# A change to a kernel

A Trainium2 kernel in Tile. Each change is traced through the code before it is run; then its result is given, and at the end why.

## The inputs

From the reference program:

~~~python
D_MODEL = 1024
BATCH = 1
SEQ = 512
DEPTH = 2
CHUNK = 64
MIX_WIDTH = D_MODEL
SSM_WIDTH = MIX_WIDTH // 2
SSM_GROUP_CH = 16
SSM_GROUPS = SSM_WIDTH // SSM_GROUP_CH
SSM_STATE = 64
DT_MIN = 1e-3
DT_MAX = 1e-1
ATTN_WIDTH = MIX_WIDTH - SSM_WIDTH
HEAD_DIM = 64
N_HEADS = ATTN_WIDTH // HEAD_DIM
Q_BLOCK = 128
IN_WIDTH = SSM_WIDTH + 3 * ATTN_WIDTH + N_HEADS
PEER_HEADS = 8
PEER_N_KEYS = 128
PEER_EXPERTS = PEER_N_KEYS * PEER_N_KEYS
PEER_TOPK = 16
PEER_QUERY_DIM = 128
PEER_HALF = PEER_QUERY_DIM // 2
PEER_BLOCK = 128
RMS_EPS = 1e-6
kernel_name = "hybrid_s5_fox_peer_trunk"
~~~

The reference program's inputs, by name, type and shape:

~~~text
x: float32 [1, 512, 1024]
norm1_g: float32 [2, 1024]
w_in: float32 [2, 1024, 2056]
ssm_lambda_re: float32 [2, 32, 64]
ssm_lambda_im: float32 [2, 32, 64]
ssm_log_dt: float32 [2, 32]
ssm_b_re: float32 [2, 32, 64, 16]
ssm_b_im: float32 [2, 32, 64, 16]
ssm_c_re: float32 [2, 32, 16, 64]
ssm_c_im: float32 [2, 32, 16, 64]
ssm_d: float32 [2, 32, 16]
ssm_w_glu: float32 [2, 512, 512]
ssm_b_glu: float32 [2, 512]
fox_b_f: float32 [2, 8]
g_ssm_out: float32 [2, 512]
g_attn_out: float32 [2, 512]
w_o: float32 [2, 1024, 1024]
norm2_g: float32 [2, 1024]
peer_w_q: float32 [2, 1024, 1024]
peer_keys: float32 [2, 8, 2, 128, 64]
peer_u: float32 [2, 16384, 1024]
peer_v: float32 [2, 16384, 1024]
norm_f: float32 [1024]
~~~

## The kernel

This version passes the check below.

~~~python
import math
from contextlib import ExitStack
import concourse.bass as bass
import concourse.tile as tile
from concourse import mybir
from concourse._compat import with_exitstack
F32 = mybir.dt.float32
F32R = mybir.dt.float32r
BF = mybir.dt.bfloat16
I32 = mybir.dt.int32
U32 = mybir.dt.uint32
AF = mybir.ActivationFunctionType
OP = mybir.AluOpType
AX = mybir.AxisListType
PSUM = bass.MemoryType.PSUM
DRAM = bass.MemoryType.DRAM
L, S, D = 2, 512, 1024
TB = S // 128
KD = D // 128
NPR = 16
NT = 384
NTB = NT // 128
NBLK = 128
NAHEAD = 96
GLAG = 2
STB, TMB = 1, 1
AHEAD = 100
EPS = 1e-6
NEG = -3.0e38
C_GS, C_GA, C_BG = 0, 4, 8
NCOL = 12
class Net:
    def __init__(s, ctx, tc, a):
        s.tc, s.nc, s.a = tc, tc.nc, a
        s.keep = ctx.enter_context(tc.tile_pool(name="keep", bufs=1))
        s.sb = s.keep
        s.dr = ctx.enter_context(tc.tile_pool(name="dr", bufs=1, space=DRAM))
        s.n = 0
        s.flip = 0
    def t(s, tag, shape, dt=F32, bufs=1):
        s.n += 1
        return s.sb.tile([128] + list(shape), dt, name=f"{tag}_{s.n}", tag=tag, bufs=bufs)
    def phase(s, name):
        net = s
        class P:
            def __enter__(self):
                net.n += 1
                self.outer = net.sb
                self.pool = net.tc.tile_pool(name=f"{name}_{net.n}", bufs=1, reuse_waits="tile")
                net.sb = self.pool.__enter__()
                return net.sb
            def __exit__(self, *e):
                net.sb = self.outer
                return self.pool.__exit__(*e)
        return P()
    def k(s, tag, shape, dt=F32, bufs=1):
        s.n += 1
        return s.keep.tile([128] + list(shape), dt, name=f"{tag}_{s.n}", tag=tag, bufs=bufs)
    def tm(s, tag, shape, dt=F32, bufs=1):
        s.n += 1
        return s.mix.tile([128] + list(shape), dt, name=f"{tag}_{s.n}", tag=tag, bufs=bufs)
    def psum(s, name):
        net = s
        class P:
            def __enter__(self):
                net.n += 1
                self.pool = net.tc.tile_pool(name=f"{name}_{net.n}", bufs=1, space=PSUM, reuse_waits="tile")
                net.ps = self.pool.__enter__()
            def __exit__(self, *e):
                return self.pool.__exit__(*e)
        return P()
    BANKS = dict(pj=4, p5=2, pt=2, pa=2, pb=6)
    def p(s, tag):
        s.n += 1
        return s.ps.tile([128, 512], F32, name=f"{tag}_{s.n}", tag=tag, bufs=s.BANKS[tag])
    def evac(s, out, in_):
        s.flip ^= 1
        if s.flip:
            s.nc.scalar.activation(out, in_, AF.Copy)
        else:
            s.nc.vector.tensor_copy(out, in_)
    def consts(s):
        nc, a = s.nc, s.a
        io = s.t("io", [128])
        nc.gpsimd.iota(io, pattern=[[1, 128]], base=0, channel_multiplier=0,
                       allow_small_or_imprecise_dtypes=True)
        rel = s.t("rel", [128])
        nc.gpsimd.iota(rel, pattern=[[1, 128]], base=0, channel_multiplier=-1,
                       allow_small_or_imprecise_dtypes=True)
        s.iota = io
        s.ident = s.t("ident", [128])
        nc.vector.tensor_scalar(s.ident, rel, 0.0, None, op0=OP.is_equal)
        s.identb = s.t("identb", [128], BF)
        nc.vector.tensor_copy(s.identb, s.ident)
        s.maskb = s.t("maskb", [128], BF)
        nc.vector.tensor_scalar(s.maskb, rel, 0.0, -1.0e30, op0=OP.is_gt, op1=OP.mult)
        s.ones = s.t("ones", [8])
        nc.vector.memset(s.ones, 1.0)
        s.half = s.t("half", [2])
        nc.vector.memset(s.half, 0.0)
        nc.vector.memset(s.half[0:64, 0:1], 1.0)
        nc.vector.memset(s.half[64:128, 1:2], 1.0)
        s.nhalf = s.t("nhalf", [2])
        nc.vector.tensor_scalar(s.nhalf, s.half, -1.0, None, op0=OP.mult)
        s.r4 = s.t("r4", [L, NPR])
        s.wi = 0
        s.cols = s.t("cols", [L, NCOL])
        nc.sync.dma_start(s.cols, a["cols"])
        s.fb = s.t("fb", [L])
        nc.sync.dma_start(s.fb[0:8], a["fox_b"])
    def load_x(s):
        s.h = s.k("h", [TB, D])
        xr = s.a["x"].rearrange("(b p) d -> p b d", p=128)
        for b in range(TB):
            s.nc.sync.dma_start(s.h[:, b], xr[:, b])
    def wload(s, src, shape):
        raw = s.k("raw", [1024], bufs=5)
        v = s.view(raw, shape)
        s.nc.sync.dma_start(v, src)
        return raw, shape
    def wsplit(s, w, pool=False):
        raw, shape = w
        hi = s.k("hi", [1024], F32R, bufs=3)
        lo = s.k("lo", [1024], F32R, bufs=3)
        eng = s.nc.gpsimd if pool else s.nc.vector
        with s.tc.high_priority(offset=AHEAD):
            s.nc.scalar.activation(hi, raw, AF.Copy)
            ins = eng.tensor_tensor(lo, raw, hi, op=OP.subtract)
        if pool:
            s.pace = ins
        return s.view(hi, shape), s.view(lo, shape)
    @staticmethod
    def view(x, shape):
        if len(shape) == 2:
            return x.rearrange("p (a b) -> p a b", a=shape[0])
        return x
    def stream(s, specs, depth=2, ahead=3):
        raws, out = {}, {}
        n = len(specs)
        def fetch(i):
            for k in range(i, min(i + ahead, n)):
                if k not in raws:
                    raws[k] = s.wload(*specs[k][:2])
            for k in range(i, min(i + depth, n)):
                if k not in out:
                    out[k] = s.wsplit(raws[k], specs[k][2] if len(specs[k]) > 2 else False)
        for i in range(n):
            fetch(i)
            yield out.pop(i)
    def mm3(s, ps, lh, ll, rh, rl, start, stop):
        mm = s.nc.tensor.matmul
        mm(ps, lh, rh, start=start, stop=False)
        mm(ps, lh, rl, start=False, stop=False)
        mm(ps, ll, rh, start=False, stop=stop)
    def rstd(s, ssq, n, width):
        nc = s.nc
        m = s.k("rs_m", [16], bufs=4)[:, :n]
        nc.vector.tensor_scalar(m, ssq, 1.0 / width, EPS, op0=OP.mult, op1=OP.add)
        q = s.k("rs_q", [16], bufs=4)[:, :n]
        nc.scalar.activation(q, m, AF.Sqrt)
        r = s.k("rs_r", [16], bufs=4)[:, :n]
        nc.vector.reciprocal(r, q)
        return r
    def norm_T(s, gain, gb, xt, xb, pt):
        nc = s.nc
        nc.scalar.dma_start(gb, bass.AP(tensor=gain.tensor, offset=gain.offset + s.l * D, ap=[[0, 128], [1, D]]))
        x1 = s.k("x1", [KD, S], F32R)
        x2 = s.k("x2", [KD, S], F32R)
        for b in range(TB):
            ts = slice(b * 128, (b + 1) * 128)
            ssq = s.k("ssq", [16], bufs=4)
            xn = s.t(xt[b % len(xt)], [D], bufs=xb)
            nc.scalar.activation(xn, s.h[:, b], AF.Square, accum_out=ssq[:, 0:1])
            r = s.rstd(ssq[:, 0:1], 1, D)
            nc.vector.scalar_tensor_tensor(xn, s.h[:, b], r, gb, op0=OP.mult, op1=OP.mult)
            for q in range(2):
                p = s.p(pt)
                for k in range(4):
                    nc.tensor.transpose(p[:, k * 128:(k + 1) * 128], xn[:, (4 * q + k) * 128:(4 * q + k + 1) * 128],
                                        s.ident)
                pk = p.rearrange("p (k t) -> p k t", k=4)
                nc.scalar.activation(x1[:, 4 * q:4 * q + 4, ts], pk, AF.Copy)
                nc.vector.tensor_tensor(x2[:, 4 * q:4 * q + 4, ts], pk, x1[:, 4 * q:4 * q + 4, ts], op=OP.subtract)
        s.x1, s.x2 = x1, x2
        return xn
    def s5_prep(s, l, engs, ptag):
        nc, a = s.nc, s.a
        v = nc.vector
        scr = s.dr.tile([128, 7, NPR, 128], F32, name=f"s5p{l}", tag=f"s5p{l}")
        s.s5p[l] = scr
        sm = s.t("psm", [64, NPR])
        idx = [0]
        def new():
            idx[0] += 1
            return sm[:, idx[0] - 1]
        lr, li, dt = new(), new(), new()
        nc.sync.dma_start(lr, a["lam_re"][l])
        nc.sync.dma_start(li, a["lam_im"][l])
        ld = a["log_dt"]
        for g in range(2):
            nc.sync.dma_start(dt[g * 64:(g + 1) * 64],
                              bass.AP(tensor=ld.tensor, offset=ld.offset + l * 2 * NPR + g,
                                      ap=[[0, 64], [2, NPR]]))
        bc = s.t("pbc", [4, NPR, 16])
        for i, n in enumerate(("b_re", "b_im", "c_re", "c_im")):
            nc.sync.dma_start(bc[:, i], a[n][l])
        dsk = s.t("pdsk", [NPR])
        for j in range(4):
            nc.sync.dma_start(dsk[32 * j:32 * j + 32], a["d_skip"][l])
        nc.scalar.activation(dt, dt, AF.Exp)
        mag, th = new(), new()
        v.tensor_mul(mag, lr, dt)
        nc.scalar.activation(mag, mag, AF.Exp)
        v.tensor_mul(th, li, dt)
        M = 12582912.0
        P1, P2 = 6.28125, 0.0019350051879882812
        P3 = 2 * math.pi - P1 - P2
        def trig(shift):
            k, r = new(), new()
            v.tensor_scalar(k, th, 1.0 / (2 * math.pi), shift / (2 * math.pi), op0=OP.mult, op1=OP.add)
            v.tensor_scalar(k, k, M, M, op0=OP.add, op1=OP.subtract)
            v.scalar_tensor_tensor(r, k, -P1, th, op0=OP.mult, op1=OP.add)
            v.scalar_tensor_tensor(r, k, -P2, r, op0=OP.mult, op1=OP.add)
            v.scalar_tensor_tensor(r, k, -P3, r, op0=OP.mult, op1=OP.add)
            if shift:
                v.tensor_scalar(r, r, shift, None, op0=OP.add)
            v.tensor_scalar(r, r, math.pi, -math.pi, op0=OP.min, op1=OP.max)
            nc.scalar.activation(r, r, AF.Sin)
            return r
        si = trig(0.0)
        co = trig(math.pi / 2)
        t1, t2 = new(), new()
        v.tensor_mul(t1, si, si)
        v.tensor_mul(t2, co, co)
        v.tensor_add(t1, t1, t2)
        v.tensor_scalar(t1, t1, -0.5, 1.5, op0=OP.mult, op1=OP.add)
        v.tensor_mul(si, si, t1)
        v.tensor_mul(co, co, t1)
        def cmul(o, x, y):
            q1, q2 = new(), new()
            v.tensor_mul(q1, x[0], y[0])
            v.tensor_mul(q2, x[1], y[1])
            v.tensor_sub(o[0], q1, q2)
            v.tensor_mul(q1, x[0], y[1])
            v.tensor_mul(q2, x[1], y[0])
            v.tensor_add(o[1], q1, q2)
            idx[0] -= 2
            return o
        a1 = (new(), new())
        v.tensor_mul(a1[0], mag, co)
        v.tensor_mul(a1[1], mag, si)
        a2 = cmul((new(), new()), a1, a1)
        a3 = cmul((new(), new()), a2, a1)
        a4 = cmul((new(), new()), a2, a2)
        v.tensor_mul(t1, mag, mag)
        v.tensor_mul(s.r4[:, l], t1, t1)
        v.tensor_mul(t1, lr, lr)
        v.tensor_mul(t2, li, li)
        v.tensor_add(t1, t1, t2)
        v.reciprocal(t2, t1)
        nr, q = new(), new()
        v.tensor_scalar(nr, a1[0], -1.0, None, op0=OP.add)
        z = (new(), new())
        v.tensor_mul(q, nr, lr)
        v.tensor_mul(t1, a1[1], li)
        v.tensor_add(q, q, t1)
        v.tensor_mul(z[0], q, t2)
        v.tensor_mul(q, a1[1], lr)
        v.tensor_mul(t1, nr, li)
        v.tensor_sub(q, q, t1)
        v.tensor_mul(z[1], q, t2)
        e1 = cmul((new(), new()), (co, si), (co, si))
        pw = [cmul((new(), new()), e1, e1)]
        for _ in range(6):
            pw.append(cmul((new(), new()), pw[-1], pw[-1]))
        for qd in range(4):
            ps = slice(4 * qd, 4 * qd + 4)
            eng = engs[qd % len(engs)]
            E = s.t("pE", [2, 4, 128])
            T = s.t("pT", [2, 4, 128])
            eng.memset(E[:, 0, :, 0:1], 1.0)
            eng.memset(E[:, 1, :, 0:1], 0.0)
            n = 1
            for cur in pw:
                bcast = [c[:, ps, None].to_broadcast([128, 4, n]) for c in cur]
                x = [E[:, i, :, 0:n] for i in range(2)]
                o = [E[:, i, :, n:2 * n] for i in range(2)]
                tt = [T[:, i, :, 0:n] for i in range(2)]
                tt2 = [T[:, i, :, 64:64 + n] for i in range(2)]
                eng.tensor_tensor(tt[0], x[0], bcast[0], op=OP.mult)
                eng.tensor_tensor(tt[1], x[1], bcast[1], op=OP.mult)
                eng.tensor_tensor(tt2[0], x[0], bcast[1], op=OP.mult)
                eng.tensor_tensor(tt2[1], x[1], bcast[0], op=OP.mult)
                eng.tensor_tensor(o[0], tt[0], tt[1], op=OP.subtract)
                eng.tensor_tensor(o[1], tt2[0], tt2[1], op=OP.add)
                n *= 2
            nc.scalar.dma_start(scr[:, 0:2, ps], E)
            W = s.t("pW", [8, 4, 16])
            Pc = s.t("pT", [2, 4, 4, 16])
            b16 = lambda x: x[:, ps, None].to_broadcast([128, 4, 16])
            y = [bc[:, i, ps] for i in range(4)]
            def cm16(o0, o1, x, y0, y1, neg=False):
                w = s.wi = (s.wi + 1) % 2
                q1, q2, q3, q4 = (W[:, 4 * w + i] for i in range(4))
                v.tensor_mul(q1, b16(x[0]), y0)
                v.tensor_mul(q2, b16(x[1]), y1)
                v.tensor_mul(q3, b16(x[0]), y1)
                v.tensor_mul(q4, b16(x[1]), y0)
                v.tensor_sub(o0, q1, q2)
                if neg:
                    v.scalar_tensor_tensor(o1, q3, -1.0, q4, op0=OP.mult, op1=OP.subtract)
                else:
                    v.tensor_add(o1, q3, q4)
            P = [s.t(f"pP{i}", [4, 4, 2, 16]) for i in range(2)]
            bb = [Pc[:, i, :, 3] for i in range(2)]
            cm16(bb[0], bb[1], z, y[0], y[1])
            for j, ap in ((2, a1), (1, a2), (0, a3)):
                cm16(Pc[:, 0, :, j], Pc[:, 1, :, j], ap, bb[0], bb[1])
            def spread(o, x, m):
                v.tensor_tensor(o.rearrange("p r j g h -> p (r j) g h"),
                                x.rearrange("p r j h -> p (r j) h")[:, :, None, :].to_broadcast([128, 4 * m, 2, 16]),
                                s.half[:, None, :, None].to_broadcast([128, 4 * m, 2, 16]), op=OP.mult)
            for i in range(2):
                spread(P[i], Pc[:, i], 4)
            Cc = s.t("pT", [2, 4, 4, 16])
            for j, ap in enumerate((a1, a2, a3, a4)):
                cm16(Cc[:, 0, :, j], Cc[:, 1, :, j], ap, y[2], y[3], True)
            W2 = s.t("pE", [2, 4, 4, 2, 16])
            for i in range(2):
                spread(W2[:, i], Cc[:, i], 4)
            nc.scalar.dma_start(scr[:, 4:6, ps], W2.rearrange("p i r a b c -> p i r (a b c)"))
            Cb = s.t("pC", [2, 4, 2, 16])
            for i in range(2):
                v.tensor_tensor(Cb[:, i], y[2 + i][:, :, None, :].to_broadcast([128, 4, 2, 16]),
                                (s.half, s.nhalf)[i][:, None, :, None].to_broadcast([128, 4, 2, 16]), op=OP.mult)
            W1 = s.t("pT", [2, 4, 128])
            for i in range(2):
                p = s.p(ptag)
                for r in range(4):
                    nc.tensor.transpose(p[:, r * 128:(r + 1) * 128],
                                        P[i][:, r].rearrange("p a b c -> p (a b c)"), s.ident)
                s.evac(W1[:, i].rearrange("p a b -> p (a b)"), p)
            nc.scalar.dma_start(scr[:, 2:4, ps], W1)
            W3 = s.t("pW3", [4, 4, 32])
            nc.gpsimd.memset(W3, 0.0)
            kp = s.p(ptag)
            kv = kp[:, 0:128].rearrange("p (r c) -> p r c", r=4)
            for r in range(4):
                for i in range(2):
                    nc.tensor.matmul(kv[:, r], P[i][:, r].rearrange("p a b c -> p (a b c)"),
                                     Cb[:, i, r].rearrange("p a b -> p (a b)"), start=(i == 0), stop=(i == 1))
            v.tensor_copy(W3[:, :, 3], kv)
            for j in (2, 1, 0):
                for jj in range(j + 1):
                    src = 32 * (3 - j + jj)
                    v.tensor_copy(W3[32 * jj:32 * jj + 32, :, j], kv[src:src + 32])
            dg = s.t("pC", [4, 32])
            for j in range(4):
                pr = slice(32 * j, 32 * j + 32)
                v.tensor_mul(dg[pr], dsk[pr, ps, None].to_broadcast([32, 4, 32]),
                             s.ident[pr, None, 32 * j:32 * j + 32].to_broadcast([32, 4, 32]))
                v.tensor_add(W3[pr, :, j], W3[pr, :, j], dg[pr])
            nc.scalar.dma_start(scr[:, 6, ps], W3.rearrange("p r a b -> p r (a b)"))
            yield
    def mixer(s):
        nc, a, l = s.nc, s.a, s.l
        v = nc.vector
        qa = [s.t(f"q{i}", [2, S]) for i in range(4)]
        ka = None
        s.norm_T(a["norm1_g"], s.t("gt", [D]), ("k0", "k1", "k2", "k3"), 1, "pj")
        x1, x2 = s.x1, s.x2
        wv = a["w_in"][l].rearrange("(k p) c -> p k c", p=128)
        specs = [(wv[:, 2 * i:2 * i + 2, 0:512], [2, 512]) for i in range(4)]
        for cb in [16] + list(range(4, 12)):
            specs.append((wv[:, :, 128 * cb:128 * cb + 128], [8, 128]))
        specs += [(wv[:, 2 * i:2 * i + 2, 1536:2048], [2, 512]) for i in range(4)]
        ws = s.stream(specs)
        un = s.t("un", [NPR, 4, 32])
        pu = [s.p("pj") for _ in range(4)]
        for i in range(4):
            wh, wl = next(ws)
            for kk in range(2):
                k = 2 * i + kk
                for j in range(4):
                    s.mm3(pu[j], x1[:, k, j::4], x2[:, k, j::4], wh[:, kk], wl[:, kk], k == 0, k == 7)
        for j in range(4):
            s.evac(un[:, :, j], pu[j].rearrange("p (r c) -> p r c", r=NPR))
        if l == 0:
            with s.phase("prep"):
                list(s.s5_prep(0, (nc.vector, nc.gpsimd), "pt"))
        gT = s.t("gt", [4, 512])
        with s.phase("s5"):
            s.s5(un, gT)
            pf = s.p("pj")
            wh, wl = next(ws)
            for k in range(KD):
                s.mm3(pf, wh[:, k], wl[:, k], x1[:, k], x2[:, k], k == 0, k == 7)
            fz = s.t("fz", [2, S])
            f0, f1 = fz[0:8, 0], fz[0:8, 1]
            v.tensor_scalar(f0, pf[0:8], s.fb[0:8, l:l + 1], None, op0=OP.add)
            nc.scalar.activation(f1, f0, AF.Abs)
            nc.scalar.activation(f1, f1, AF.Exp, scale=-1.0)
            nc.scalar.activation(f1, f1, AF.Ln, bias=1.0)
            v.scalar_tensor_tensor(f0, f0, 0.0, f1, op0=OP.min, op1=OP.subtract)
            v.tensor_tensor_scan(f1, s.ones[0:8, 0:1].to_broadcast([8, S]), f0, 0.0, op0=OP.mult, op1=OP.add)
            v.tensor_scalar(f0, f1, -1.0, None, op0=OP.mult)
            ka = [s.tm(f"k{i}", [2, S]) for i in range(4)]
            for i in range(4):
                nc.gpsimd.memset(qa[i][64:66], 1.0)
                nc.gpsimd.memset(ka[i][64:66], 1.0)
                nc.scalar.dma_start(qa[i][64:65], f1[2 * i:2 * i + 2])
                nc.scalar.dma_start(ka[i][65:66], f0[2 * i:2 * i + 2])
            for cb in range(8):
                wh, wl = next(ws)
                p = s.p("pj")
                for k in range(KD):
                    s.mm3(p, wh[:, k], wl[:, k], x1[:, k], x2[:, k], k == 0, k == 7)
                for hh in range(2):
                    hd = 2 * (cb % 4) + hh
                    src = p[64 * hh:64 * hh + 64]
                    if cb < 4:
                        nc.scalar.activation(qa[hd // 2][0:64, hd % 2], src, AF.Copy, scale=0.125)
                    else:
                        v.tensor_copy(ka[hd // 2][0:64, hd % 2], src)
            vv = s.tm("v", [TB, 512])
            pv = [s.p("pj") for _ in range(4)]
            for i in range(4):
                wh, wl = next(ws)
                for kk in range(2):
                    k = 2 * i + kk
                    for b in range(4):
                        sl = slice(b * 128, b * 128 + 128)
                        s.mm3(pv[b], x1[:, k, sl], x2[:, k, sl], wh[:, kk], wl[:, kk], k == 0, k == 7)
            for b in range(4):
                s.evac(vv[:, b], pv[b])
            s.glu(gT)
        with s.phase("att"):
            op = s.out_proj()
            s.attention(qa, ka, vv, op)
            for _ in op:
                pass
    def s5(s, un, gT):
        nc, l = s.nc, s.l
        v = nc.vector
        scr = s.s5p[l]
        for qd in range(4):
            w = s.t("s1", [7, 512], bufs=2)
            nc.sync.dma_start(w.rearrange("p c (r x) -> p c r x", r=4), scr[:, :, 4 * qd:4 * qd + 4])
            pu = s.p("p5")
            for r in range(4):
                nc.tensor.transpose(pu[:, r * 128:(r + 1) * 128],
                                    un[:, 4 * qd + r].rearrange("p a b -> p (a b)"), s.ident)
            U = s.t("u", [512], bufs=2)
            nc.scalar.activation(U, pu, AF.Copy)
            pw = [s.p("p5"), s.p("p5")]
            for r in range(4):
                sl = slice(r * 128, r * 128 + 128)
                for i in range(2):
                    nc.tensor.matmul(pw[i][:, sl], w[:, 2 + i, sl], U[:, sl], start=True, stop=True)
            co, si = w[:, 0], w[:, 1]
            st = s.t("st", [2, 512], bufs=2)
            tmp = lambda: s.t("tm", [512], bufs=2)
            t0, t1 = tmp(), tmp()
            v.tensor_mul(st[:, 0], pw[0], co)
            v.tensor_mul(t0, pw[1], si)
            v.tensor_add(st[:, 0], st[:, 0], t0)
            v.tensor_mul(st[:, 1], pw[1], co)
            v.tensor_mul(t1, pw[0], si)
            v.tensor_sub(st[:, 1], st[:, 1], t1)
            for r in range(4):
                sl = slice(r * 128, r * 128 + 128)
                d0 = s.r4[:, l, 4 * qd + r:4 * qd + r + 1].to_broadcast([128, 128])
                for i in range(2):
                    v.tensor_tensor_scan(st[:, i, sl], d0, st[:, i, sl], 0.0, op0=OP.mult, op1=OP.add)
            ss = s.t("ss", [2, 4, 132], bufs=2)
            nc.gpsimd.memset(ss[:, :, :, 0:1], 0.0)
            o = [ss[:, i, :, 1:129] for i in range(2)]
            q4 = lambda x: x.rearrange("p (r c) -> p r c", r=4)
            t0, t1 = tmp(), tmp()
            v.tensor_mul(o[0], q4(st[:, 0]), q4(co))
            v.tensor_mul(t0, st[:, 1], si)
            v.tensor_sub(o[0], o[0], q4(t0))
            v.tensor_mul(o[1], q4(st[:, 1]), q4(co))
            v.tensor_mul(t1, st[:, 0], si)
            v.tensor_add(o[1], o[1], q4(t1))
            py = s.p("pt")
            for r in range(4):
                sl = slice(r * 128, r * 128 + 128)
                nc.tensor.matmul(py[:, sl], ss[:, 0, r, 0:128], w[:, 4, sl], start=True, stop=False)
                nc.tensor.matmul(py[:, sl], ss[:, 1, r, 0:128], w[:, 5, sl], start=False, stop=False)
                nc.tensor.matmul(py[:, sl], U[:, sl], w[:, 6, sl], start=False, stop=True)
            gn = s.t("tm", [4, 128], bufs=2)
            nc.scalar.activation(gn.rearrange("p j (r c) -> p r j c", r=4),
                                 py.rearrange("p (r j c) -> p r j c", r=4, j=4), AF.Gelu_apprx_tanh)
            pg = s.p("pt")
            for j in range(4):
                nc.tensor.transpose(pg[:, j * 128:(j + 1) * 128], gn[:, j], s.ident)
            s.evac(gT[:, qd].rearrange("p (c j) -> p j c", j=4), pg.rearrange("p (j c) -> p j c", j=4))
    def glu(s, gT):
        nc, a, l = s.nc, s.a, s.l
        wg = [s.wload(a["w_glu"][l].rearrange("(k p) c -> p k c", p=128)[:, 2 * i:2 * i + 2], [2, 512])[0]
              for i in range(2)]
        sg = s.t("s1", [4, 512], bufs=2)
        for c in range(4):
            p = s.p("pt")
            for k in range(4):
                nc.tensor.matmul(p, wg[k // 2][:, (k % 2) * 512 + c * 128:(k % 2) * 512 + c * 128 + 128],
                                 gT[:, k], start=(k == 0), stop=(k == 3))
            nc.scalar.activation(sg[:, c], p, AF.Sigmoid, bias=s.cols[:, l, C_BG + c:C_BG + c + 1])
        for c in range(4):
            nc.vector.tensor_mul(gT[:, c], gT[:, c], sg[:, c])
        sq = s.t("s1", [4, 512], bufs=2)
        nc.scalar.activation(sq, gT, AF.Square)
        p = s.p("pt")
        for b in range(TB):
            for c in range(4):
                nc.tensor.matmul(p[:, 8 * b:8 * b + 8], sq[:, c, b * 128:b * 128 + 128], s.ones,
                                 start=(c == 0), stop=(c == 3))
        r = s.rstd(p[:, 0:32:8], TB, 512)
        s.r_ssm = [r[:, b:b + 1] for b in range(TB)]
        s.m1 = s.k("x1", [KD, S], F32R)
        s.m2 = s.k("x2", [KD, S], F32R)
        for c in range(4):
            g = s.cols[:, l, C_GS + c:C_GS + c + 1]
            nc.scalar.activation(s.m1[:, c], gT[:, c], AF.Copy, scale=g)
            nc.vector.scalar_tensor_tensor(s.m2[:, c], gT[:, c], g, s.m1[:, c], op0=OP.mult, op1=OP.subtract)
    def attention(s, qa, ka, vv, op):
        nc, a, l = s.nc, s.a, s.l
        v = nc.vector
        ya = s.t("ya", [4, 512])
        for hp in range(4):
            po = s.p("pt")
            for hh in range(2):
                hd = 2 * hp + hh
                PT = s.t("pt", [4, 512], bufs=2)
                for qb in range(TB):
                    kl = (qb + 1) * 128
                    qs = slice(qb * 128, kl)
                    p = s.p("pj")
                    nc.tensor.matmul(p[:, :kl], qa[hp][0:66, hh, qs], ka[hp][0:66, hh, :kl], start=True, stop=False)
                    nc.tensor.matmul(p[:, qs], s.identb, s.maskb, start=False, stop=True)
                    st = s.t("ast", [4], bufs=8)
                    v.tensor_reduce(st[:, 0:1], p[:, :kl], AX.X, OP.max, negate=True)
                    P = s.t("p", [512], bufs=6)
                    nc.scalar.activation(P[:, :kl], p[:, :kl], AF.Exp, bias=st[:, 0:1], accum_out=st[:, 1:2])
                    v.reciprocal(st[:, 2:3], st[:, 1:2])
                    v.tensor_scalar(P[:, :kl], P[:, :kl], st[:, 2:3], None, op0=OP.mult)
                    pt = s.p("p5")
                    for kb in range(qb + 1):
                        nc.tensor.transpose(pt[:, kb * 128:(kb + 1) * 128], P[:, kb * 128:(kb + 1) * 128], s.ident)
                    s.evac(PT[:, 0:qb + 1, qs], pt[:, :kl].rearrange("p (a b) -> p a b", b=128))
                o = po[64 * hh:64 * hh + 64]
                for kb in range(TB):
                    nc.tensor.matmul(o[:, kb * 128:], vv[:, kb, hd * 64:hd * 64 + 64], PT[:, kb, kb * 128:],
                                     start=(kb == 0), stop=(kb == 3))
            s.evac(ya[:, hp], po)
            next(op)
            next(op)
        sq = s.t("pt", [4, 512], bufs=2)
        nc.scalar.activation(sq, ya, AF.Square)
        p = s.p("pj")
        for b in range(TB):
            for c in range(4):
                nc.tensor.matmul(p[:, 8 * b:8 * b + 8], sq[:, c, b * 128:b * 128 + 128], s.ones,
                                 start=(c == 0), stop=(c == 3))
        r = s.rstd(p[:, 0:32:8], TB, 512)
        s.r_att = [r[:, b:b + 1] for b in range(TB)]
        for c in range(4):
            g = s.cols[:, l, C_GA + c:C_GA + c + 1]
            nc.scalar.activation(s.m1[:, 4 + c], ya[:, c], AF.Copy, scale=g)
            nc.vector.scalar_tensor_tensor(s.m2[:, 4 + c], ya[:, c], g, s.m1[:, 4 + c],
                                           op0=OP.mult, op1=OP.subtract)
    def out_proj(s):
        nc, a, l = s.nc, s.a, s.l
        wo = a["w_o"][l].rearrange("(k p) c -> p k c", p=128)
        specs = [(wo[:, 2 * i:2 * i + 2, 512 * hf:512 * hf + 512], [2, 512])
                 for grp in range(2) for hf in range(2) for i in range(2 * grp, 2 * grp + 2)]
        ws = s.stream(specs)
        for grp in range(2):
            for hf in range(2):
                w = [next(ws) for _ in range(2)]
                for b in range(TB):
                    r = (s.r_att if grp else s.r_ssm)[b]
                    po = s.p("pt")
                    for i in range(4):
                        k = 4 * grp + i
                        x = [m[:, k, 128 * b:128 * b + 128] for m in (s.m1, s.m2)]
                        s.mm3(po, x[0], x[1], w[i // 2][0][:, i % 2], w[i // 2][1][:, i % 2], i == 0, i == 3)
                    hs = s.h[:, b, 512 * hf:512 * hf + 512]
                    nc.vector.scalar_tensor_tensor(hs, po, r, hs, op0=OP.mult, op1=OP.add)
                    yield
    def route(s):
        nc, a, l = s.nc, s.a, s.l
        keys = s.t("keys", [8, 128])
        nc.sync.dma_start(keys, a["keys"][l])
        wq = a["w_q"][l].rearrange("(k p) c -> p k c", p=128)
        ws = s.stream([(wq[:, :, 128 * i:128 * i + 128], [8, 128]) for i in range(8)])
        qT = s.t("t16", [8, S], bufs=2)
        for hd in range(8):
            wh, wl = next(ws)
            p = s.p("pb")
            for k in range(KD):
                s.mm3(p, wh[:, k], wl[:, k], s.x1[:, k], s.x2[:, k], k == 0, k == 7)
            s.evac(qT[:, hd], p)
        s.idT = s.t("idt", [3, NT])
        for b in (3, 0, 1, 2):
            s.route_block(b, qT, keys)
    def route_block(s, b, qT, keys):
        nc, l = s.nc, s.l
        v = nc.vector
        sc = s.t("t8", [16, 128], bufs=2)
        s4 = sc.rearrange("p (h s) n -> p h s n", s=2)
        for hf in range(2):
            ps = [s.p("pb") for _ in range(2)]
            for q in range(4):
                hd = 4 * hf + q
                for sd in range(2):
                    pr = slice(64 * sd, 64 * sd + 64)
                    nc.tensor.matmul(ps[sd][:, q * 128:(q + 1) * 128], qT[pr, hd, b * 128:b * 128 + 128],
                                     keys[pr, hd], start=True, stop=True)
            for sd in range(2):
                nc.scalar.activation(s4[:, 4 * hf:4 * hf + 4, sd], ps[sd].rearrange("p (a b) -> p a b", a=4), AF.Copy)
        w = s.t("small", [16, 128], bufs=2)
        cut = lambda i, n: w[:, i:i + n].rearrange("p a b -> p (a b)")
        lists = lambda x: x.rearrange("p (h s k) -> p h s k", h=8, s=2)
        picks = lambda x: x.rearrange("p (h k) -> p h k", h=8)
        sides = lambda x: x.rearrange("p (s h k) -> p s h k", s=2, h=8)
        tv = lists(cut(0, 2))
        ti = lists(cut(2, 2).bitcast(U32))
        for li in range(16):
            x = sc[:, li]
            o, oi = tv[:, li // 2, li % 2], ti[:, li // 2, li % 2]
            v.max(o[:, 0:8], x)
            v.max_index(oi[:, 0:8], o[:, 0:8], x)
            v.match_replace(x, o[:, 0:8], x, NEG)
            v.max(o[:, 8:16], x)
            v.max_index(oi[:, 8:16], o[:, 8:16], x)
        tf = lists(cut(4, 2))
        v.tensor_copy(tf, ti)
        cand = s.t("cand", [8, 80])
        v.tensor_tensor(cand[:, :, 0:16], tv[:, :, 0, 0:1].to_broadcast([128, 8, 16]), tv[:, :, 1], op=OP.add)
        v.tensor_tensor(cand[:, :, 16:72].rearrange("p h (a b) -> p h a b", b=8),
                        tv[:, :, 0, 1:8, None].to_broadcast([128, 8, 7, 8]),
                        tv[:, :, 1, None, 0:8].to_broadcast([128, 8, 7, 8]), op=OP.add)
        v.tensor_tensor(cand[:, :, 72:80], tv[:, :, 0, 8:16], tv[:, :, 1, 0:1].to_broadcast([128, 8, 8]), op=OP.add)
        bv = picks(cut(6, 1))
        bi = picks(cut(7, 1).bitcast(U32))
        for hd in range(8):
            x = cand[:, hd]
            v.max(bv[:, hd, 0:8], x)
            v.max_index(bi[:, hd, 0:8], bv[:, hd, 0:8], x)
            v.match_replace(x, bv[:, hd, 0:8], x, NEG)
            v.max(bv[:, hd, 8:16], x)
            v.max_index(bi[:, hd, 8:16], bv[:, hd, 8:16], x)
        ru, cu = cut(8, 1).bitcast(U32), cut(9, 1).bitcast(U32)
        rf, cf, t1, t2 = (cut(i, 1) for i in (10, 11, 12, 13))
        biu = cut(7, 1).bitcast(U32)
        v.tensor_scalar(ru, biu, 3, None, op0=OP.logical_shift_right)
        v.tensor_scalar(cu, biu, 7, None, op0=OP.bitwise_and)
        v.tensor_copy(rf, ru)
        v.tensor_copy(cf, cu)
        v.scalar_tensor_tensor(t1, rf, 9.0, cf, op0=OP.is_equal, op1=OP.mult)
        v.tensor_scalar(t2, rf, 1.0, 8.0, op0=OP.is_equal, op1=OP.mult)
        v.tensor_sub(cf, cf, t1)
        v.tensor_add(cf, cf, t2)
        v.tensor_scalar(rf, rf, -1.0, 0.0, op0=OP.add, op1=OP.max)
        v.tensor_add(rf, rf, t1)
        ii = sides(cut(12, 2))
        for sd, pick in enumerate((picks(rf), picks(cf))):
            oh = s.t("t8", [8, 16, 16], bufs=2)
            for hd in range(8):
                v.tensor_tensor(oh[:, hd], pick[:, hd, :, None].to_broadcast([128, 16, 16]),
                                s.iota[:, None, 0:16].to_broadcast([128, 16, 16]), op=OP.is_equal)
                nc.gpsimd.tensor_tensor(oh[:, hd], oh[:, hd],
                                        tf[:, hd, sd, None, :].to_broadcast([128, 16, 16]), op=OP.mult)
            v.tensor_reduce(ii[:, sd], oh, AX.X, OP.add)
        g = s.gate if b == 3 else cut(14, 1)
        g3 = picks(g)
        v.tensor_tensor(g3, bv, bv[:, :, 0:1].to_broadcast([128, 8, 16]), op=OP.subtract)
        nc.scalar.activation(g, g, AF.Exp)
        sm = cut(15, 1).rearrange("p (a h) -> p a h", h=8)
        v.tensor_reduce(sm[:, 0], g3, AX.X, OP.add)
        v.reciprocal(sm[:, 1], sm[:, 0])
        v.tensor_tensor(g3, g3, sm[:, 1, :, None].to_broadcast([128, 8, 16]), op=OP.mult)
        i0, i1 = (ii[:, q].rearrange("p h k -> p (h k)") for q in range(2))
        if b == 3:
            fi = cut(14, 1)
            v.scalar_tensor_tensor(fi, i0, 128.0, i1, op0=OP.mult, op1=OP.add)
            if l:
                v.tensor_scalar(fi, fi, float(l * NBLK * 128), None, op0=OP.add)
            v.tensor_copy(s.idx, fi)
        else:
            p = s.p("pb")
            nc.tensor.transpose(p[:, 0:128], i0, s.ident)
            nc.tensor.transpose(p[:, 128:256], i1, s.ident)
            nc.tensor.transpose(p[:, 256:384], g, s.ident)
            ts = slice(b * 128, b * 128 + 128)
            v.tensor_copy(s.idT[:, 0:2, ts], p[:, 0:256].rearrange("p (a b) -> p a b", a=2))
            v.tensor_copy(s.idT[:, 2, ts], p[:, 256:384])
    def gates(s):
        nc = s.nc
        v = nc.vector
        gd = s.dr.tile([NT // 32, 128, 128, 32], F32, name=f"gd{s.l}", tag="gd")
        idT = s.idT
        n2 = s.t("n2", [NT])
        v.tensor_scalar(n2, idT[:, 1], -1.0, None, op0=OP.mult)
        for tg in range(NT // 32):
            stg = s.t("t16", [128, 32], bufs=2)
            for e in range(4):
                t0 = tg * 32 + e * 8
                o2 = s.t("t8", [2, 8, 128], bufs=2)
                if e % 2:
                    v.tensor_tensor(o2[:, 0], s.iota[:, None, :].to_broadcast([128, 8, 128]),
                                    idT[:, 1, t0:t0 + 8, None].to_broadcast([128, 8, 128]), op=OP.is_equal)
                else:
                    for t in range(8):
                        nc.scalar.activation(o2[:, 0, t], s.iota, AF.Abs, bias=n2[:, t0 + t:t0 + t + 1])
                    nc.scalar.activation(o2[:, 0], o2[:, 0], AF.Relu, bias=1.0, scale=-1.0)
                for t in range(8):
                    v.tensor_scalar(o2[:, 1, t], s.iota, idT[:, 0, t0 + t:t0 + t + 1], idT[:, 2, t0 + t:t0 + t + 1],
                                    op0=OP.is_equal, op1=OP.mult)
                for f in range(2):
                    p = s.p("pb")
                    for t in range(4):
                        nc.tensor.matmul(p[:, t * 128:(t + 1) * 128], o2[:, 0, 4 * f + t], o2[:, 1, 4 * f + t],
                                         start=True, stop=True)
                    s.evac(stg[:, :, e * 8 + f * 4:e * 8 + f * 4 + 4].rearrange("p i t -> p t i"),
                           p.rearrange("p (t i) -> p t i", t=4))
            nc.scalar.dma_start(gd[tg], stg)
        s.gd = gd
    def u_stage(s, w, out):
        nc = s.nc
        wh, wl = w
        p = s.p("pa")
        for k in range(KD):
            s.mm3(p[:, :NT], wh[:, k], wl[:, k], s.x1[:, k, :NT], s.x2[:, k, :NT], k == 0, k == 7)
        nc.scalar.activation(out, p[:, :NT], AF.Gelu_apprx_tanh)
    def v_stage(s, w, act, gate, first, last):
        nc = s.nc
        v = nc.vector
        c = s.t("c", [1, NT], bufs=2)
        cc = s.t("cc", [2, NT], F32R, bufs=3)
        ch, cl = cc[:, 0], cc[:, 1]
        with s.tc.high_priority(offset=AHEAD):
            v.tensor_tensor(c[:, 0].rearrange("p (g t) -> p g t", t=32), act.rearrange("p (g t) -> p g t", t=32),
                            gate, op=OP.mult)
            nc.scalar.activation(ch, c[:, 0], AF.Copy)
            v.tensor_tensor(cl, c[:, 0], ch, op=OP.subtract)
        wh, wl = w
        for tb in range(NTB):
            sl = slice(tb * 128, tb * 128 + 128)
            for x, y, e in ((ch, wh, 0), (ch, wl, 1), (cl, wh, 2)):
                for hf in range(2):
                    nc.tensor.matmul(s.pv[tb][hf], x[:, sl], y[:, 512 * hf:512 * hf + 512],
                                     start=(first and e == 0), stop=(last and e == 2))
    def gather_step(s):
        nc, a = s.nc, s.a
        k = s.gk
        s.gk += 1
        if k < 128:
            r = [s.ga.tile([128, D], F32, name=f"{n}{s.l}_{k}", tag=n, bufs=GLAG + 1) for n in ("ru", "rv")]
            off = bass.IndirectOffsetOnAxis(ap=s.idx[:, k:k + 1], axis=0)
            with s.tc.issue_after(getattr(s.pace, "ins", s.pace)):
                for o, n in zip(r, ("u_flat", "v_flat")):
                    nc.gpsimd.indirect_dma_start(out=o, out_offset=None, in_=a[n], in_offset=off)
            s.grow[k] = r
        if 0 <= k - GLAG < 128:
            s.gather_sum(k - GLAG)
    def gather_sum(s, k):
        nc = s.nc
        v = nc.vector
        ru, rv = s.grow.pop(k)
        acc = s.h[:, 3]
        c = s.ga.tile([128, 4], F32, name=f"gc{s.l}_{k}", tag="gc", bufs=4)
        v.scalar_tensor_tensor(ru, ru, 1.0, s.hn, op0=OP.mult, op1=OP.mult, accum_out=c[:, 0:1])
        nc.scalar.activation(c[:, 1:2], c[:, 0:1], AF.Gelu_apprx_tanh)
        v.tensor_tensor(c[:, 2:3], c[:, 1:2], s.gate[:, k:k + 1], op=OP.mult)
        v.scalar_tensor_tensor(acc, rv, c[:, 2:3], acc, op0=OP.mult, op1=OP.add)
    def peer(s, prep_next):
        nc, a, l = s.nc, s.a, s.l
        s.ga = s.sb
        s.gk = 0
        s.grow = {}
        s.hn = s.t("hn", [D])
        s.idx = s.t("idx", [128], I32)
        s.gate = s.t("gate", [128])
        uT, vt = a["peer_uT"][l], a["peer_v"][l]
        uspec = lambda b: (uT[b].rearrange("p k e -> p (k e)"), [8, 128], b < NAHEAD)
        vspec = lambda b: (vt[128 * b:128 * b + 128], [1024], b % 4 == 0)
        M = NAHEAD
        order = []
        done = 0
        for i in range(NBLK - M):
            order.append(("u", M + i))
            upto = (i + 1) * M // (NBLK - M)
            order += [("v", j) for j in range(done, upto)]
            done = upto
            order.append(("v", M + i))
        specs = [uspec(b) for b in range(M)] + [(uspec if kd == "u" else vspec)(b) for kd, b in order]
        with s.phase("one"):
            gb = s.ga.tile([128, D], F32, name=f"gb{l}", tag="ru", bufs=GLAG + 1)
            xn = s.norm_T(a["norm2_g"], gb, ("t8",), 2, "pb")
            nc.gpsimd.tensor_copy(s.hn, xn)
            s.route()
            s.gates()
            ws = s.stream(specs, depth=2, ahead=4)
            ad = s.dr.tile([M, 128, NT], F32, name=f"ad{l}", tag="ad")
            for b in range(M):
                o = s.t("ao", [NT], bufs=3)
                s.u_stage(next(ws), o)
                nc.scalar.dma_start(ad[b], o)
                if b % 2:
                    s.gather_step()
        with s.phase("two"):
            s.pv = [[s.p("pb") for _ in range(2)] for _ in range(NTB)]
            G, A = {}, {}
            def gate_of(b):
                key = (b // 4, b < M)
                if key not in G:
                    g = s.t("g0" if b < M else "g1", [NT // 32, 4, 32], bufs=2)
                    q = b - b % 4
                    nc.scalar.dma_start(g, s.gd[:, :, q:q + 4].rearrange("g p i t -> p g i t"))
                    G[key] = g
                return G[key][:, :, b % 4]
            def act_of(b):
                if b >= M:
                    return A.pop(b)
                if b // 4 not in A:
                    t = s.t("ar", [4, NT], bufs=2)
                    q = b - b % 4
                    nc.scalar.dma_start(t, ad[q:q + 4].rearrange("b p t -> p b t"))
                    A[b // 4] = t
                return A[b // 4][:, b % 4]
            nv = 0
            prep = iter(())
            if prep_next:
                prep = s.s5_prep(l + 1, (nc.vector,), "pa")
            for i, (kd, b) in enumerate(order):
                w = next(ws)
                if kd == "u":
                    o = s.t("au", [NT], bufs=2)
                    s.u_stage(w, o)
                    A[b] = o
                else:
                    s.v_stage(w, act_of(b), gate_of(b), nv == 0, nv == NBLK - 1)
                    nv += 1
                if i % 2:
                    s.gather_step()
                if i % (len(order) // 5) == 10:
                    next(prep, None)
            while s.gk < 128 + GLAG:
                s.gather_step()
            list(prep)
            for tb in range(NTB):
                for hf in range(2):
                    hs = s.h[:, tb, 512 * hf:512 * hf + 512]
                    nc.vector.tensor_tensor(hs, s.pv[tb][hf], hs, op=OP.add)
    def final(s):
        nc, a = s.nc, s.a
        gb = s.t("gb", [D])
        nf = a["norm_f"]
        nc.scalar.dma_start(gb, bass.AP(tensor=nf.tensor, offset=nf.offset, ap=[[0, 128], [1, D]]))
        o = a["out"].rearrange("(b p) d -> p b d", p=128)
        for b in range(TB):
            ssq = s.k("ssq", [16], bufs=4)
            xn = s.t("xo", [D], bufs=4)
            nc.scalar.activation(xn, s.h[:, b], AF.Square, accum_out=ssq[:, 0:1])
            r = s.rstd(ssq[:, 0:1], 1, D)
            nc.vector.scalar_tensor_tensor(xn, s.h[:, b], r, gb, op0=OP.mult, op1=OP.mult)
            nc.sync.dma_start(o[:, b], xn)
def build(ctx, tc, a, layers=L, parts=("mix", "peer")):
    n = Net(ctx, tc, a)
    n.consts()
    n.load_x()
    n.s5p = {}
    n.l = 0
    for l in range(layers):
        n.l = l
        if "mix" in parts:
            with n.psum("pmix"), n.phase("mix") as n.mix:
                n.mixer()
        if "peer" in parts:
            with n.psum("ppeer"), n.phase("peer"):
                n.peer(l + 1 < layers)
    with n.phase("fin"):
        n.final()
    return n
def layout(inp):
    import numpy as np
    c = np.ascontiguousarray
    f = lambda n: np.asarray(inp[n])
    o = {}
    o["x"] = c(f("x").reshape(S, D))
    w = f("w_in")
    wp = np.zeros((L, D, 2176), w.dtype)
    wp[:, :, :w.shape[2]] = w
    o["w_in"] = wp
    def col(n, k):
        return f(n).reshape(L, k, 128).transpose(2, 0, 1)
    o["cols"] = c(np.concatenate([col("g_ssm_out", 4), col("g_attn_out", 4), col("ssm_b_glu", 4)], axis=2))
    o["fox_b"] = c(f("fox_b_f").T)
    st = lambda n: c(f(n).reshape(L, 16, 2, 64).transpose(0, 2, 3, 1).reshape(L, 128, 16))
    o["lam_re"], o["lam_im"] = st("ssm_lambda_re"), st("ssm_lambda_im")
    o["log_dt"] = c(f("ssm_log_dt"))
    sb = lambda n: c(f(n).reshape(L, 16, 2, 64, 16).transpose(0, 2, 3, 1, 4).reshape(L, 128, 16, 16))
    o["b_re"], o["b_im"] = sb("ssm_b_re"), sb("ssm_b_im")
    sc = lambda n: c(f(n).reshape(L, 16, 2, 16, 64).transpose(0, 2, 4, 1, 3).reshape(L, 128, 16, 16))
    o["c_re"], o["c_im"] = sc("ssm_c_re"), sc("ssm_c_im")
    o["d_skip"] = c(f("ssm_d").reshape(L, 16, 2, 16).transpose(0, 2, 3, 1).reshape(L, 32, 16))
    o["w_glu"], o["w_o"], o["w_q"] = c(f("ssm_w_glu")), c(f("w_o")), c(f("peer_w_q"))
    o["norm1_g"], o["norm2_g"] = c(f("norm1_g")), c(f("norm2_g"))
    o["keys"] = c(f("peer_keys").transpose(0, 2, 4, 1, 3).reshape(L, 128, 8, 128))
    o["peer_u"] = c(f("peer_u"))
    o["peer_uT"] = c(f("peer_u").reshape(L, 128, 128, 8, 128).transpose(0, 1, 4, 3, 2))
    o["peer_v"] = c(f("peer_v"))
    o["norm_f"] = c(f("norm_f"))
    return o
def views(a):
    a = dict(a)
    if "peer_u" in a:
        a["u_flat"] = a["peer_u"].rearrange("l e d -> (l e) d")
        a["v_flat"] = a["peer_v"].rearrange("l e d -> (l e) d")
    return a
def kernel(**inputs):
    import numpy as _np
    import concourse.bacc as _bacc
    from concourse.bass_utils import run_bass_kernel_spmd as _run
    nc = _bacc.Bacc("TRN2", target_bir_lowering=False, num_devices=1)
    arrays, a = {}, {}
    for name, arr in layout(inputs).items():
        arrays[f"in_{name}_dram"] = arr
        a[name] = nc.dram_tensor(f"in_{name}_dram", arr.shape, mybir.dt.from_np(arr.dtype), kind="ExternalInput").ap()
    a["out"] = nc.dram_tensor("out_0_dram", (S, D), F32, kind="ExternalOutput").ap()
    with tile.TileContext(nc, schedule_with_timeline_sim=True) as tc:
        with ExitStack() as ctx:
            build(ctx, tc, views(a))
    r = _run(nc, [arrays], core_ids=[0])
    return r.results[0]["out_0_dram"].reshape(1, S, D)
~~~

## The check

Each version is built for the chip and then run in the instruction-level simulator with its race detector on. The run must end, and the outputs must be finite and agree with the reference within bounds. A version can fail by a data race, a semaphore race, a deadlock, NaN or inf, wrong values, a read of memory that it has not written, or a refusal by the build. The simulator fills memory that was never written with NaN and refuses most reads of bytes that still belong to an earlier tile. Tile gives a tile its slot at its first write; tiles of one tag take their slots in the order in which the code first writes them, while other ready work may be reordered; a deadlock over slots is found when the kernel is built.

## Change 1, to the kernel above

~~~diff
--- before.py
+++ after.py
@@ -276,8 +276,8 @@
         for qd in range(4):
             ps = slice(4 * qd, 4 * qd + 4)
             eng = engs[qd % len(engs)]
-            E = s.t("pE", [2, 4, 128])
-            T = s.t("pT", [2, 4, 128])
+            E = s.t("pE", [2, 4, 128], bufs=len(engs))
+            T = s.t("pX", [2, 4, 128], bufs=len(engs))
             eng.memset(E[:, 0, :, 0:1], 1.0)
             eng.memset(E[:, 1, :, 0:1], 0.0)
             n = 1
@@ -325,7 +325,7 @@
             Cc = s.t("pT", [2, 4, 4, 16])
             for j, ap in enumerate((a1, a2, a3, a4)):
                 cm16(Cc[:, 0, :, j], Cc[:, 1, :, j], ap, y[2], y[3], True)
-            W2 = s.t("pE", [2, 4, 4, 2, 16])
+            W2 = s.t("pX", [2, 4, 4, 2, 16], bufs=len(engs))
             for i in range(2):
                 spread(W2[:, i], Cc[:, i], 4)
             nc.scalar.dma_start(scr[:, 4:6, ps], W2.rearrange("p i r a b c -> p i r (a b c)"))
@@ -385,25 +385,25 @@
                     s.mm3(pu[j], x1[:, k, j::4], x2[:, k, j::4], wh[:, kk], wl[:, kk], k == 0, k == 7)
         for j in range(4):
             s.evac(un[:, :, j], pu[j].rearrange("p (r c) -> p r c", r=NPR))
+        pf = s.p("pj")
+        wh, wl = next(ws)
+        for k in range(KD):
+            s.mm3(pf, wh[:, k], wl[:, k], x1[:, k], x2[:, k], k == 0, k == 7)
+        fz = s.t("gt", [2, S])
+        f0, f1 = fz[0:8, 0], fz[0:8, 1]
+        v.tensor_scalar(f0, pf[0:8], s.fb[0:8, l:l + 1], None, op0=OP.add)
+        nc.scalar.activation(f1, f0, AF.Abs)
+        nc.scalar.activation(f1, f1, AF.Exp, scale=-1.0)
+        nc.scalar.activation(f1, f1, AF.Ln, bias=1.0)
+        v.scalar_tensor_tensor(f0, f0, 0.0, f1, op0=OP.min, op1=OP.subtract)
+        v.tensor_tensor_scan(f1, s.ones[0:8, 0:1].to_broadcast([8, S]), f0, 0.0, op0=OP.mult, op1=OP.add)
+        v.tensor_scalar(f0, f1, -1.0, None, op0=OP.mult)
         if l == 0:
             with s.phase("prep"):
                 list(s.s5_prep(0, (nc.vector, nc.gpsimd), "pt"))
         gT = s.t("gt", [4, 512])
         with s.phase("s5"):
             s.s5(un, gT)
-            pf = s.p("pj")
-            wh, wl = next(ws)
-            for k in range(KD):
-                s.mm3(pf, wh[:, k], wl[:, k], x1[:, k], x2[:, k], k == 0, k == 7)
-            fz = s.t("fz", [2, S])
-            f0, f1 = fz[0:8, 0], fz[0:8, 1]
-            v.tensor_scalar(f0, pf[0:8], s.fb[0:8, l:l + 1], None, op0=OP.add)
-            nc.scalar.activation(f1, f0, AF.Abs)
-            nc.scalar.activation(f1, f1, AF.Exp, scale=-1.0)
-            nc.scalar.activation(f1, f1, AF.Ln, bias=1.0)
-            v.scalar_tensor_tensor(f0, f0, 0.0, f1, op0=OP.min, op1=OP.subtract)
-            v.tensor_tensor_scan(f1, s.ones[0:8, 0:1].to_broadcast([8, S]), f0, 0.0, op0=OP.mult, op1=OP.add)
-            v.tensor_scalar(f0, f1, -1.0, None, op0=OP.mult)
             ka = [s.tm(f"k{i}", [2, S]) for i in range(4)]
             for i in range(4):
                 nc.gpsimd.memset(qa[i][64:66], 1.0)
@@ -489,7 +489,7 @@
                 nc.tensor.matmul(py[:, sl], ss[:, 0, r, 0:128], w[:, 4, sl], start=True, stop=False)
                 nc.tensor.matmul(py[:, sl], ss[:, 1, r, 0:128], w[:, 5, sl], start=False, stop=False)
                 nc.tensor.matmul(py[:, sl], U[:, sl], w[:, 6, sl], start=False, stop=True)
-            gn = s.t("tm", [4, 128], bufs=2)
+            gn = s.t("gn", [4, 128])
             nc.scalar.activation(gn.rearrange("p j (r c) -> p r j c", r=4),
                                  py.rearrange("p (r j c) -> p r j c", r=4, j=4), AF.Gelu_apprx_tanh)
             pg = s.p("pt")
~~~

### Trace

1. The diff, hunk by hunk.
   - Hunk 1, `s5_prep`: `E` keeps tag `pE` but gets `bufs=len(engs)`. `T` leaves tag `pT` for a new tag `pX` with `bufs=len(engs)`.
   - Hunk 2, `s5_prep`: `W2` leaves `pE` for `pX`, same bufs.
   - Hunk 3, `mixer`: the forget-gate projection (`pf`, `next(ws)`, the f0/f1 chain) moves ahead of `prep` and `s5`. `fz` moves from the `s5` pool's tag `fz` to the `mix` pool's tag `gt` (one slot), shared with the gain tile and `gT`. The eight DMAs that read `f0` and `f1` stay after `s.s5(un, gT)`.
   - Hunk 4, `s5`: `gn` leaves tag `tm` for its own tag `gn`, one slot.

2. `pE` and `pX` in layer 0, two engines. First writes on `pX` run T(0), W2(0), T(1), W2(1), up to W2(3), over two slots. T(0) takes slot 0, W2(0) slot 1, T(1) slot 0, W2(1) slot 1. T(0) is last read by `eng.tensor_tensor(o[1], tt2[0], tt2[1], op=OP.add)` in its last doubling, which needs nothing later. W2(0) is released by `nc.scalar.dma_start(scr[:, 4:6, ps], W2...)`. Could T(1) be needed before W2(0) is written? W2(0) needs `Cc` from `pT`, and its chain runs through qd 0 only. No edge returns to T(1), so this costs overlap and makes no cycle. `E` has a tag to itself and is read by its own store.

3. The same tags in phase `two`, where `engs` is `(nc.vector,)`. One slot serves T(0), W2(0), T(1) in turn. T(0) ends before `Pc` is computed, W2(0) ends with its store, and only then comes T(1). The order is linear. `pT` now holds only `Pc`, `Cc` and `W1`. `Pc` ends in `spread(P[i], Pc[:, i], 4)` before `Cc` is written, and `Cc` ends in the second `spread` before `W1`.

4. Are the bytes written before they are read? In the last doubling n=64, `tt` covers 0:64 and `tt2` covers 64:128 of `T`. Each is written in the same trip. `E` grows from column 0, set by the two memsets. `W2` is written whole by the two `spread` calls. This closes.

5. Space, in bytes per partition. `keep`: raw 20480, hi 12288, lo 12288, h 16384, x1 16384, x2 16384, the small statistics tiles 1024, the constants about 2400; about 97632. Of about 212992 usable, 115360 remain.
   - `mix`: q 16384, gt 8192, k 16384, un 8192, v 8192 = 57344. `fz` is 4096 and `gT` 8192, so `gt` does not grow. 58016 remain.
   - `prep`: 4096 + 4096 + 64 + pE 8192 + pX 8192 + pT 4096 + pW 2048 + pP 4096 + pC 1024 + pW3 2048 = 37952. It fits.
   - `s5`: s1 28672, u 4096, st 8192, tm 4096, ss 8448, gn 2048 = 55552. It fits by 2464. Earlier it held `fz` 4096 in place of `gn` 2048, so this phase shrinks.
   - Phase `two`: the peer pool is 29824, leaving 85536. c 3072, cc 9216, g0, g1 and ar 36864, au 3072, prep 29760 with the new `pX` 4096: 81984. It fits by 3552, and it is smaller than phase `one` at 82944.

6. The moved projection. `pf` is the fifth `pj` tile after the four `pu`, so it takes the bank of `pu[0]`, freed by `s.evac(un[:, :, j], ...)`, which comes earlier in the code. `specs` puts cb=16 fifth, and `next(ws)` here is the fifth pull, so the weights match. The stream holds splits 4 and 5 against three `hi` slots. `x1` and `x2` are complete from `norm_T`. The matmuls start with k == 0 and stop with k == 7.

7. The gate chain. `f0` is written from `pf[0:8]` and `s.fb[0:8]`, `f1` by Abs, and the scan reads `s.ones`. Only partitions 0:8 are written and only they are read by the DMAs. The operands are unchanged, apart from the slot.

8. The `gt` tag: gain tile `gb`, then `fz`, then `gT`, one slot. `gb` ends at the last `scalar_tensor_tensor` of `norm_T`, so `fz` can start. The serious question is `gT`: its first write is the evac `gT[:, qd]` at qd=0 in `s5`, while `fz` is still to be read by `nc.scalar.dma_start(qa[i][64:65], f1[2 * i:2 * i + 2])` and `ka[i][65:66]`, later in the code. A tile is released only after all its accessors, so the evac must wait for those eight DMAs. No stale read can result. The remaining danger is a slot deadlock.

9. Do the DMAs depend on `gT`? They need `f0` and `f1` (step 7) and the memsets of `qa[i][64:66]` and `ka[i][64:66]`. `qa` has a fresh slot per tag. `ka[i]` takes the single slot of tag `k0` to `k3`, held before by `xn` of block i and freed by the transposes in `norm_T`. Both are in the `mix` pool, so neither waits for `s5` memory. Nothing in that chain needs `un`, `gT`, a `pt` bank or an `s5` tile.

10. Can they get past the blocked work? At qd 0, `py` and `pg` occupy both `pt` banks. `pg(0)` stays until the evac, and `py(1)` takes the other bank. `pg(1)` takes it after `py(1)`, `py(2)` then parks, and later `ss` memsets may park for a slot. The ka memsets and the DMAs are ready work of other tags, and ready work may be placed ahead of work that is not. They go onto the Pool and Activation queues before the parked instructions. ScalarE's queue is strict FIFO in the Trainium skill's PSUM page, but the order is chosen at build, so an unplaceable evac is not queued in front of them. The graph is acyclic, and `fz` is released after the DMAs complete. If the scheduler held strict code order here, the result would be a build deadlock; that is the residual risk.

11. `gn` has its own slot. It is written by the Gelu activation for all four j and read by four transposes, and the next qd waits for them. `tm` now cycles exactly four tiles per qd over two slots: the first pair ends in the `st` updates before the second is written. This closes.

12. Layer 1 opens a new `mix` pool and repeats steps 6 to 11 without `prep`. `s5p[1]` was written in phase `two` into DRAM with all seven planes per quarter, as before.

13. Weighing. Space, initialisation, operand legality and banks close. The riskiest access is `gT`'s first write into the slot of a still-read `fz`. It closes on the DMAs depending only on `f0`, `f1` and free `q`/`k` slots, so they can be placed earlier. The forecast is a pass, with a slot deadlock at build as the main alternative.

Verdict before the run: it passes the check (chance of passing: 66 in 100).

### Result

The version passed the check.

## Why change 1 passed

A near version deadlocked:

~~~text
DeadlockException: Deadlock detected!
Tile pW3_107_775 (needed by I-776, InstMemset from kernel.py::345) is waiting for a slot of tag 'pW3' of pool 'prep_76' (bufs=1); all of that tag's slots are held by pW3_92_624.
Tile pC_94_642 (needed by I-643, InstTensorTensor from kernel.py::360) is waiting for a slot of tag 'pC' of pool 'prep_76' (bufs=1); all of that tag's slots are held by pC_88_607.
Tile pT_87_603 (needed by I-604, InstTensorTensor from kernel.py::320) is waiting for a slot of tag 'pT' of pool 'prep_76' (bufs=1); all of that tag's slots are held by pT_86_578.
[cut]
~~~

From that version to this one:

~~~diff
--- before.py
+++ after.py
@@ -326,5 +326,5 @@
             for j, ap in enumerate((a1, a2, a3, a4)):
                 cm16(Cc[:, 0, :, j], Cc[:, 1, :, j], ap, y[2], y[3], True)
-            W2 = s.t("pT", [2, 4, 4, 2, 16])
+            W2 = s.t("pX", [2, 4, 4, 2, 16], bufs=len(engs))
             for i in range(2):
                 spread(W2[:, i], Cc[:, i], 4)
~~~

The easiest place to break is the slot of `W2`. `spread(W2[:, i], Cc[:, i], 4)` reads `Cc` while it first writes `W2`, so the two must be able to live together. `Cc` stays in `pT`, one slot, and this version gives `W2` its slot by `s.t("pX", [2, 4, 4, 2, 16], bufs=len(engs))`. With one engine, `pX` has one slot, but its earlier tenant `T` is dead once the doublings end.

The near version had `W2` in `pT`. The message's `pT_87_603` waits for the slot of `pT_86_578`. Counting the 15 tile names per quarter makes these `W2` and `Cc` of quarter 0. `Cc` is released only after both spreads, and the first spread needs the slot: a cycle of one instruction. The rule, that a tile keeps its slot until its accessors are done, comes from the message and the code.

The other two lines likely follow. `W1` is behind `W2` in `pT`, so its two transpose tiles keep both `pt` banks. `kp` then gets none, `Cb` (`pC_88_607`) stays, `dg` (`pC_94_642`) waits, and `W3` (`pW3_92_624`) stays.

The original kernel kept `W2` in `pE`, also apart from `Cc`. The second risk, `gT` behind `fz` in `gt`, closes because the eight DMAs need no `gT`.

On a chip. No chip run of this version is shown, and a pass in the simulator leaves that open.

The trace in hindsight. Step 3 came nearest to deciding it: `pT` holds only `Pc`, `Cc` and `W1`, and `Cc` ends in the second `spread` before `W1`. It never said that `W2` must not share its source's single slot, which is what the near run shows; the trace ranked `gT` and `fz` as the riskiest pair instead.

Step 6 is false in "the fifth `pj` tile after the four `pu`": `pf` is the first after them, and the thirteenth `pj` tile of the layer, since `norm_T` takes eight. It does reuse the bank of `pu[0]`.

The byte totals of step 5 recount correctly.

Step 10 rested on how the builder places ready work past parked work. The pass settles that the `gt` sharing does not deadlock here, and that the space fits.

To carry over. When a tile moves to another pool tag with one slot, check whether the instruction that first writes it also reads the tile now holding that slot; if so, the old tile is never released and the new one never gets the slot. Then follow what later tiles of that tag keep held.
